# A change to a kernel

A Trainium2 kernel in Tile for eight cores. Each change is traced through the code before it is run; then its result is given, and at the end why.

## The inputs

From the reference program:

~~~python
D_MODEL = 1024
BATCH = 1
SEQ = 256
DEPTH = 1
N_MIXERS = 2
EPS = 1e-5
CONV_WIDTH = 31
CONF_INNER = D_MODEL
SSM_EXPAND = 2
D_INNER = SSM_EXPAND * D_MODEL
SSM_HEAD_DIM = 64
SSM_HEADS = D_INNER // SSM_HEAD_DIM
SSM_GROUPS = 8
SSM_STATE = 128
SSM_CONV = 4
SSD_CHUNK = 128
SSM_CONV_DIM = D_INNER + 2 * SSM_GROUPS * SSM_STATE
SSM_IN_WIDTH = 2 * D_INNER + 2 * SSM_GROUPS * SSM_STATE + SSM_HEADS
N_EXPERTS = 32
TOP_K = 4
D_FF = D_MODEL
SWIGLU_LIMIT = 7.0
SWIGLU_ALPHA = 1.702
MOE_BLOCK = 256
kernel_name = 'hybrid_conformer_mamba2_moe_adaln'
~~~

The reference program's inputs, by name, type and shape, before any split over the cores:

~~~text
x: bfloat16 [1, 256, 1024]
c: bfloat16 [1, 1024]
ada_w: bfloat16 [1, 1024, 6144]
ada_b: bfloat16 [1, 6144]
mix_norm_g: bfloat16 [1, 1024]
ffn_norm_g: bfloat16 [1, 1024]
conf_pw1_w: bfloat16 [1, 1024, 2048]
conf_pw1_b: bfloat16 [1, 2048]
conf_dw_w: bfloat16 [1, 31, 1024]
conf_dw_b: bfloat16 [1, 1024]
conf_ln_g: bfloat16 [1, 1024]
conf_ln_b: bfloat16 [1, 1024]
conf_pw2_w: bfloat16 [1, 1024, 1024]
conf_pw2_b: bfloat16 [1, 1024]
ssm_in_w: bfloat16 [0, 1024, 6176]
ssm_conv_w: bfloat16 [0, 4, 4096]
ssm_conv_b: bfloat16 [0, 4096]
ssm_dt_bias: bfloat16 [0, 32]
ssm_a_log: bfloat16 [0, 32]
ssm_d: bfloat16 [0, 32]
ssm_norm_g: bfloat16 [0, 2048]
ssm_out_w: bfloat16 [0, 2048, 1024]
router_w: bfloat16 [1, 1024, 32]
router_b: bfloat16 [1, 32]
exp_w1: bfloat16 [1, 32, 1024, 2048]
exp_b1: bfloat16 [1, 32, 2048]
exp_w2: bfloat16 [1, 32, 1024, 1024]
exp_b2: bfloat16 [1, 32, 1024]
final_norm_g: bfloat16 [1024]
~~~

## The kernel

This version passes the check below. Parts that the changes do not touch are left out, as marked.

~~~python
from concourse import mybir, bass
from concourse.dve_ops import TENSOR_MUL_SAT, TENSOR_TENSOR_REDUCE
from concourse.masks import make_identity
BF = mybir.dt.bfloat16
F32 = mybir.dt.float32
I32 = mybir.dt.int32
ACTF = mybir.ActivationFunctionType
ALU = mybir.AluOpType
AX = mybir.AxisListType
EPS = 1e-5
GROUPS = [list(range(8))]
def input_shard_spec():
    s8 = ("core_a", "core_b", "hbm")
    return {
        "ada_w": (None, None, s8),
        "ada_b": (None, s8),
        "conf_dw_w": (None, None, s8),
        "conf_dw_b": (None, s8),
        "conf_ln_g": (None, s8),
        "conf_ln_b": (None, s8),
        "conf_pw2_w": (None, s8, None),
        "exp_w1": (None, s8, None, None),
# ... lines 23 to 26 left out
def kernel(tc, ins, outs):
    nc = tc.nc
    sync_dep = mybir.DependencyInfo(mybir.DependencyClass.Sync, mybir.DependencyReason.DATA)
    nosync_dep = mybir.DependencyInfo(mybir.DependencyClass.NoSync, mybir.DependencyReason.DATA)
    stream = []
    def stream_load(dst, src, depth=4):
        d = nc.sync.dma_start(out=dst, in_=src)
        if len(stream) >= depth:
            tc.add_manual_dep(d.ins, stream[-depth].ins.name, sync_dep, reason="bounded stream")
        stream.append(d)
        return d
    def exchange(name, out_ap, in_ap, repeat=None, rearrange=None, **sizes):
        with tc.collective(replica_groups=GROUPS, shared_outs=[out_ap], sems=1, stream=name) as cc:
            (recv,) = cc.sems
            kw = {"repeat": repeat} if repeat else {"rearrange": rearrange}
            if sizes:
                kw["sizes"] = sizes
            inc = cc.remote_dma_broadcast_einops(out_ap, in_ap, remote_sem=recv, **kw)
            cc.wait_inc(recv, inc, acquire=[out_ap])
    ins = {k: v[tuple(slice(None) for _ in v.shape)] for k, v in ins.items()}
    x = ins["x"][0]
    out = outs[0][0]
    w1, w2 = ins["exp_w1"][0], ins["exp_w2"][0]
    from contextlib import ExitStack
    ordered = {mybir.EngineType.PE, mybir.EngineType.DVE, mybir.EngineType.Activation}
    with ExitStack() as es:
        es.enter_context(tc.manual_schedule(engines=ordered))
        const = es.enter_context(tc.sbuf_pool(name="const", bufs=1))
        wpool = es.enter_context(tc.sbuf_pool(name="wpool", bufs=1))
        early = tc.sbuf_pool(name="early", bufs=1)
        ep = early.__enter__()
        psE_cm = tc.psum_pool(name="psE", bufs=1)
        psE = psE_cm.__enter__()
        warm = ep.tile([128, 256], BF, name="warm")
        nc.vector.memset(warm[:], 0.0)
        rows = ep.tile([128, 128], BF, name="rows")
        nc.vector.memset(rows[:], 0.0)
        ones = const.tile([128, 128], BF, name="ones")
        nc.vector.memset(ones[:], 1.0)
        ident = const.tile([128, 128], BF, name="ident")
        make_identity(nc, ident[:])
        wtanh = ep.tile([128, 1], F32, name="wtanh")
        nc.scalar.activation(wtanh[:], warm[:, 0:1], ACTF.Tanh)
        pid_sp = nc.sync.partition_id()
        pid_dve = nc.vector.partition_id()
        c_sb = ep.tile([128, 8], BF, name="c_sb")
        nc.sync.dma_start(out=c_sb[:], in_=ins["c"][0].rearrange("(p k) -> p k", k=8))
        ada_sb = [const.tile([128, 2, 768], BF, name=f"ada{i}", tag=f"t{5 + i}") for i in range(4)]
        adav = ins["ada_w"][0].rearrange("(p k) f -> p k f", k=8)
        x_sb = const.tile([128, 2, 1024], BF, name="x_sb", tag="t3")
        for i in range(4):
# ... lines 78 to 81 left out
        th = ep.tile([128, 8], F32, name="th")
        nc.scalar.activation(th[:], c_sb[:], ACTF.Tanh, scale=0.5)
        adab = ep.tile([1, 768], BF, name="adab")
        d = nc.scalar.dma_start(out=adab[:], in_=ins["ada_b"])
        tc.add_manual_dep(d.ins, stream[-1].ins.name, nosync_dep, reason="the larger loads go first")
        nc.scalar.dma_start(out=rows[0:31, :], in_=ins["conf_dw_w"][0])
        nc.scalar.dma_start(out=rows[31:32, :], in_=ins["conf_dw_b"])
        pid_act = nc.scalar.partition_id()
        nc.scalar.dma_start(out=rows[34:36, :], in_=ins["conf_pw1_b"].rearrange("o (g c) -> (o g) c", g=2)[:, bass.ds(pid_act * 128, 128)])
        nc.gpsimd.dma_start(out=rows[36:44, :], in_=ins["mix_norm_g"].rearrange("o (k p) -> (o k) p", p=128))
        nc.gpsimd.dma_start(out=rows[44:108, :], in_=ins["exp_b1"][0].rearrange("e (j p) -> (e j) p", p=128))
        nc.gpsimd.dma_start(out=rows[32:33, :], in_=ins["conf_ln_g"])
        nc.gpsimd.dma_start(out=rows[33:34, :], in_=ins["conf_ln_b"])
        pw1 = const.tile([128, 8, 2, 128], BF, name="pw1", tag="t4")
        for g in (1, 0):
            src = ins["conf_pw1_w"][0][:, bass.ds(pid_sp * 128 + 1024 * g, 128)].rearrange("(k p) c -> p k c", p=128)
            for k in range(0, 8, 4):
                stream_load(pw1[:, k:k + 4, g, :], src[:, k:k + 4, :])
        pw2 = ep.tile([128, 1024], BF, name="pw2")
        stream_load(pw2[:], ins["conf_pw2_w"][0])
        w1t = [[None] * 4 for _ in range(4)]
        w2t = [[] for _ in range(4)]
        def load_w1(e, c):
            src = w1[e].rearrange("(k p) (g c f) -> p k g c f", p=128, g=2, c=4)
            a = wpool.tile([128, 8, 2, 256], BF, name="wp", bufs=12)
            for k in range(0, 8, 4):
                for g in range(2):
                    stream_load(a[:, k:k + 4, g, :], src[:, k:k + 4, g, c, :])
            w1t[e][c] = a
        def load_w2(e, lo, n):
            src = w2[e].rearrange("(k p) f -> p k f", p=128)
            b = wpool.tile([128, 8, n], BF, name="wp", bufs=12)
            step = 1024 // n
            for k in range(0, 8, step):
                stream_load(b[:, k:k + step, :], src[:, k:k + step, lo:lo + n])
            w2t[e].append((b, lo, n))
# ... lines 118 to 133 left out
        mhalf = const.tile([128, 1], F32, name="mhalf")
        nc.gpsimd.memset(mhalf[:], -0.5)
        FT = const.tile([128, 2, 32], BF, name="FT")
        nc.gpsimd.memset(FT[:], 0.0)
        inv32 = ep.tile([32, 128], BF, name="inv32")
        nc.gpsimd.memset(inv32[:], 1.0 / 32)
        invd = ep.tile([128, 1], BF, name="invd")
        nc.gpsimd.memset(invd[:], 1.0 / 1024)
        onesf = ep.tile([1, 32], F32, name="onesf")
        nc.gpsimd.memset(onesf[:], 1.0)
        upad = ep.tile([128, 286], BF, name="upad")
        nc.gpsimd.memset(upad[:, 0:30], 0.0)
        qrows = ep.tile([4, 3, 256], BF, name="qrows")
        for i, k in enumerate(("conf_pw2_b", "ffn_norm_g")):
            nc.gpsimd.dma_start(out=qrows[:, i, :], in_=ins[k].rearrange("o (q c) -> (o q) c", q=4))
        nc.gpsimd.dma_start(out=qrows[:, 2, :], in_=ins["final_norm_g"].rearrange("(q c) -> q c", q=4))
        rw = ep.tile([128, 8, 32], BF, name="rw")
        nc.gpsimd.dma_start(out=rw[:], in_=ins["router_w"][0].rearrange("(a p) e -> p a e", p=128))
        rb = ep.tile([1, 32], BF, name="rb")
        nc.gpsimd.dma_start(out=rb[:], in_=ins["router_b"])
        b2 = const.tile([4, 1024], BF, name="b2")
        nc.gpsimd.dma_start(out=b2[:], in_=ins["exp_b2"][0])
        tri = ep.tile([128, 128], BF, name="tri")
        nc.gpsimd.affine_select(out=tri[:], in_=ones[:], pattern=[[1, 128]], compare_op=ALU.is_gt, fill=0.0,
                                base=0, channel_multiplier=-1)
        iota = ep.tile([128, 256], F32, name="iota", tag="f2")
        nc.gpsimd.iota(iota[:], pattern=[[1, 256]], base=1, channel_multiplier=0, allow_small_or_imprecise_dtypes=True)
        iotab = ep.tile([128, 256], BF, name="iotab")
        nc.gpsimd.tensor_copy(iotab[:], iota[:])
        def keep_warm(n, tag):
            ps_w = psE.tile([128, 256], F32, name="ps_w", tag=tag)
            for _ in range(n):
                nc.tensor.matmul(ps_w[:], warm[:, 0:128], warm[:], start=True, stop=True)
        keep_warm(18, "b2")
        ca = ep.tile([128, 8], F32, name="ca")
        nc.vector.scalar_tensor_tensor(ca[:], th[:], 1.0, c_sb[:], op0=ALU.add, op1=ALU.mult)
        cab = ep.tile([128, 8, 32], BF, name="cab")
        nc.vector.tensor_scalar(cab[:], ca[:].unsqueeze(2).to_broadcast([128, 8, 32]), 0.5, None, op0=ALU.mult)
        identf = ep.tile([128, 128], F32, name="identf")
        nc.vector.tensor_copy(identf[:], ident[:])
        E4 = ep.tile([4, 128], BF, name="E4")
        nc.vector.tensor_copy(E4[:].rearrange("a (q i) -> a q i", i=32), ident[0:4, 0:4].unsqueeze(2).to_broadcast([4, 4, 32]))
        F16 = ep.tile([128, 16], F32, name="F16")
        nc.vector.tensor_reduce(F16[:], ident[:].rearrange("a (r p) -> a p r", p=16), axis=AX.X, op=ALU.add)
        for t in range(2):
            nc.vector.tensor_copy(FT[:, t, 16 * t:16 * t + 16], F16[:])
        rmask = ep.tile([128, 1], F32, name="rmask")
        nc.vector.tensor_reduce(rmask[:], ident[:, bass.ds(pid_dve * 16, 16)], axis=AX.X, op=ALU.add)
        ST = ep.tile([128, 2, 32], BF, name="ST")
        nc.vector.tensor_scalar(ST[:], FT[:], rmask[:, 0:1], None, op0=ALU.mult)
        I32s = ep.tile([128, 32], F32, name="I32s")
        nc.vector.tensor_reduce(I32s[:], ident[:].rearrange("a (q c) -> a c q", c=32), axis=AX.X, op=ALU.add)
        Ssum = const.tile([128, 128], F32, name="Ssum")
        nc.vector.tensor_scalar(Ssum[:].rearrange("a (q c) -> a q c", c=32), I32s[:].unsqueeze(1).to_broadcast([128, 4, 32]),
                                1.0 / 1024, None, op0=ALU.mult)
        ps_mod = [psE.tile([32, 384], F32, name=f"ps_mod{i}", tag=f"b{i}") for i in range(2)]
        ps_rows = psE.tile([128, 128], BF, name="ps_rows", tag="b4")
        for k in range(8):
            if k == 6:
                nc.tensor.transpose(ps_rows[:], rows[:], ident[:])
                for i in range(2):
                    nc.tensor.matmul(ps_mod[i][:], ones[0:1, 0:32], adab[:, 384 * i:384 * i + 384], start=False, stop=False)
            for i in range(2):
                nc.tensor.matmul(ps_mod[i][:], cab[:, k, :], ada_sb[k // 2][:, k % 2, 384 * i:384 * i + 384],
                                 start=(k == 0), stop=(k == 7))
        ssx = ep.tile([128, 2], F32, name="ssx")
        junk = ep.tile([128, 1024], BF, name="junk")
        junk2 = ep.tile([128, 1024], BF, name="junk2", tag="g")
# ... lines 202 to 204 left out
        rx = ep.tile([128, 2], F32, name="rx")
        nc.vector.tensor_scalar(ssx[:], ssx[:], EPS, None, op0=ALU.add)
        nc.gpsimd.tensor_tensor(rx[:], ssx[:], mhalf[:].to_broadcast([128, 2]), op=ALU.pow)
        xn = const.tile([128, 2, 1024], BF, name="xn", tag="t0")
        nc.vector.tensor_scalar(xn[:, 0, :], x_sb[:, 0, :], rx[:, 0:1], None, op0=ALU.mult)
        nc.vector.tensor_scalar(xn[:, 1, :], x_sb[:, 1, :], rx[:, 1:2], None, op0=ALU.mult)
        cols = const.tile([128, 128], F32, name="cols")
        nc.vector.tensor_copy(cols[:], ps_rows[:])
        for e in range(4):
            up_b = cols[:, 52 + 16 * e:60 + 16 * e]
            nc.gpsimd.tensor_scalar(up_b, up_b, 1.0, None, op0=ALU.add)
        hcol = ep.tile([128, 36], F32, name="hcol")
        nc.vector.tensor_scalar(hcol[:], cols[:, 0:36], 0.5, None, op0=ALU.mult)
        bgh, lgh, lbh = hcol[:, 35:36], hcol[:, 32:33], hcol[:, 33:34]
        diag = const.tile([128, 31, 128], BF, name="diag", tag="big")
        def diag_dve(lo, hi):
            for k in range(lo, hi):
                nc.vector.tensor_scalar(diag[:, k, :], ident[:], hcol[:, k:k + 1], None, op0=ALU.mult)
        def diag_pool(lo, hi):
            for k in range(lo, hi):
                nc.gpsimd.tensor_scalar(diag[:, k, :], ident[:], hcol[:, k:k + 1], None, op0=ALU.mult)
        def diag_act(lo, hi):
            for k in range(lo, hi):
                nc.scalar.activation(diag[:, k, :], ident[:], ACTF.Copy, scale=hcol[:, k:k + 1])
        xnT = const.tile([128, 8, 256], BF, name="xnT", tag="t1")
        pts = [psE.tile([128, 4, 256], BF, name="pt", tag=f"b{2 + kk}") for kk in range(2)]
        for k in range(8):
            for t in range(2):
                nc.tensor.transpose(pts[k // 4][:, k % 4, 128 * t:128 * t + 128], xn[:, t, 128 * k:128 * k + 128], ident[:])
        mod_src = ep.tile([32, 768], BF, name="mod_src")
        nc.vector.tensor_copy(mod_src[:, 0:384], ps_mod[0][:])
        nc.scalar.copy(mod_src[:, 384:768], ps_mod[1][:])
        modb = ep.tile([32, 8, 768], BF, name="modb")
        exchange("x0", modb[:], mod_src[:], repeat="R p f -> S p R f")
        modf = modb[:].rearrange("p r f -> p (r f)")
        nc.vector.tensor_copy(xnT[:, 0:4, :], pts[0][:])
        nc.scalar.copy(xnT[:, 4:8, :], pts[1][:])
        diag_act(23, 25)
        diag_dve(8, 23)
        diag_pool(25, 31)
        ps_q = [psE.tile([128, 512], F32, name=f"ps_q{i}", tag=f"b{5 + i}") for i in range(2)]
        nc.tensor.matmul(ps_q[0][:], E4[:], qrows[:, 0:2, :], start=True, stop=True)
        nc.tensor.matmul(ps_q[1][:, 0:256], E4[:], qrows[:, 2, :], start=True, stop=True)
        qb = ep.tile([128, 2, 256], F32, name="qb")
        fgq = const.tile([128, 256], F32, name="fgq")
        nc.scalar.copy(qb[:], ps_q[0][:])
        nc.scalar.copy(fgq[:], ps_q[1][:, 0:256])
        ps_f = psE.tile([128, 256], F32, name="ps_f", tag="b4")
        for q in range(4):
            for t in range(2):
                nc.tensor.matmul(ps_f[32 * q:32 * q + 32, :], ST[:, t, :], x_sb[:, t, 256 * q:256 * q + 256],
                                 start=(t == 0), stop=False, tile_position=(0, 32 * q), skip_group_check=True)
        keep_warm(12, "b0")
        ps_mix = psE.tile([128, 512], F32, name="ps_mix", tag="b7")
        ps_col = ps_mix[:, 256:280]
        for n in range(16):
            nc.tensor.matmul(ps_col[:, n:n + 1], modf[:, 128 * n:128 * n + 128], inv32[:, 0:1], start=True, stop=True)
        for n in range(8):
            nc.tensor.matmul(ps_col[:, 16 + n:17 + n], modf[:, 3072 + 128 * n:3200 + 128 * n], inv32[:, 0:1], start=True, stop=True)
        scol = ep.tile([128, 8], F32, name="scol")
        nc.vector.scalar_tensor_tensor(scol[:], ps_col[:, 8:16], 1.0, cols[:, 36:44], op0=ALU.add, op1=ALU.mult)
        shcol = ep.tile([128, 16], F32, name="shcol")
        nc.vector.tensor_copy(shcol[:, 0:8], ps_col[:, 0:8])
        hT = const.tile([128, 8, 256], BF, name="hT", tag="t2")
        for k in range(8):
            if k not in (2, 5, 7):
                nc.vector.tensor_scalar(hT[:, k, :], xnT[:, k, :], scol[:, k:k + 1], shcol[:, k:k + 1], op0=ALU.mult, op1=ALU.add)
            else:
                nc.scalar.activation(hT[:, k, :], xnT[:, k, :], ACTF.Identity, scale=scol[:, k:k + 1], bias=shcol[:, k:k + 1])
        keep_warm(4, "b6")
        ps_ag = [psE.tile([128, 256], F32, name=f"ps_ag{i}", tag=f"b{i}") for i in range(2)]
        for k in range(8):
            for g in (1, 0):
                nc.tensor.matmul(ps_ag[g][:], pw1[:, k, g, :], hT[:, k, :], start=(k == 0), stop=(k == 7))
        nc.vector.tensor_copy(shcol[:, 8:16], ps_col[:, 16:24])
        tg = ep.tile([128, 256], F32, name="tg", tag="f0")
        nc.scalar.activation(tg[:], ps_ag[1][:], ACTF.Tanh, scale=0.5, bias=bgh)
        av = ep.tile([128, 256], F32, name="av", tag="f1")
        nc.vector.tensor_scalar(av[:], ps_ag[0][:], cols[:, 34:35], None, op0=ALU.add)
        nc.vector.scalar_tensor_tensor(upad[:, 30:286], tg[:], 1.0, av[:], op0=ALU.add, op1=ALU.mult)
        ps_m = [psE.tile([128, 2, 256], F32, name=f"ps_m{i}", tag=f"b{5 + i}") for i in range(2)]
        for v, base in enumerate((2048, 3072, 4096)):
            for q in range(4):
                nc.tensor.matmul(ps_m[v // 2][32 * q:32 * q + 32, v % 2, :], inv32[:, 0:32],
                                 modf[:, base + 256 * q:base + 256 * q + 256], start=True, stop=True,
                                 tile_position=(0, 32 * q), skip_group_check=True)
        keep_warm(5, "b3")
        mq = ep.tile([128, 3, 256], F32, name="mq")
        nc.scalar.copy(mq[:, 0:2, :], ps_m[0][:])
        nc.scalar.copy(mq[:, 2, :], ps_m[1][:, 0, :])
        g1q, sh2q, sc2q = (mq[:, i, :] for i in range(3))
        ps_cv = psE.tile([128, 256], F32, name="ps_cv", tag="b2")
        for k in range(8, 31):
            nc.tensor.matmul(ps_cv[:], diag[:, k, :], upad[:, k:k + 256], start=(k == 8), stop=(k == 30))
        acc = [ep.tile([128, 256], F32, name=f"acc{i}", tag=t) for i, t in enumerate(("f0", "f1"))]
        nc.vector.tensor_scalar(acc[0][:], upad[:, 0:256], hcol[:, 0:1], cols[:, 31:32], op0=ALU.mult, op1=ALU.add)
        for k in range(1, 8):
            nc.vector.scalar_tensor_tensor(acc[k % 2][:], upad[:, k:k + 256], hcol[:, k:k + 1], acc[(k + 1) % 2][:],
                                           op0=ALU.mult, op1=ALU.add)
        u = ep.tile([128, 256], BF, name="u")
        usq = ep.tile([128, 256], BF, name="usq")
        nc.vector.tensor_tensor(u[:], ps_cv[:], acc[1][:], op=ALU.add)
        nc.vector.tensor_tensor(usq[:], u[:], u[:], op=ALU.mult)
        g2r = ep.tile([4, 1024], F32, name="g2r")
        g2c = const.tile([128, 8], F32, name="g2c")
        ps_g2c = ps_mix[:, 352:360]
        for n in range(8):
            nc.tensor.matmul(ps_g2c[:, n:n + 1], modf[:, 5120 + 128 * n:5248 + 128 * n], inv32[:, 0:1], start=True, stop=True)
        pw2g = ep.tile([128, 1024], BF, name="pw2g", tag="g")
        def gate_rows(h):
            ps_g1 = psE.tile([128, 512], F32, name="ps_g1", tag="b5")
            nc.tensor.matmul(ps_g1[:], inv32[:], modf[:, 2048 + 512 * h:2560 + 512 * h], start=True, stop=True)
            ps_g2 = psE.tile([4, 512], F32, name="ps_g2", tag="b6")
            nc.tensor.matmul(ps_g2[:], inv32[:, 0:4], modf[:, 5120 + 512 * h:5632 + 512 * h], start=True, stop=True)
            return ps_g1, ps_g2
        def gate_rows_out(h, ps_g1, ps_g2):
            nc.vector.scalar_tensor_tensor(pw2g[:, 512 * h:512 * h + 512], ps_g1[:], 0.5, pw2[:, 512 * h:512 * h + 512],
                                           op0=ALU.mult, op1=ALU.mult)
            nc.scalar.copy(g2r[:, 512 * h:512 * h + 512], ps_g2[:])
        gr = gate_rows(0)
        ps_st = psE.tile([128, 4], F32, name="ps_st", tag="b3")
# ... lines 326 to 328 left out
        st_src = ep.tile([128, 4], F32, name="st_src")
        nc.vector.tensor_copy(st_src[:], ps_st[:])
        st_all = ep.tile([128, 8, 4], F32, name="st_all")
        exchange("x1", st_all[:], st_src[:], repeat="R p f -> S p R f")
        ps_uT = psE.tile([128, 2, 128], BF, name="ps_uT", tag="b1")
        for t in range(2):
            nc.tensor.transpose(ps_uT[:, t, :], u[:, 128 * t:128 * t + 128], ident[:])
        rwf = ep.tile([128, 8, 32], F32, name="rwf")
        nc.vector.tensor_copy(rwf[:], rw[:])
        rbf = ep.tile([1, 32], F32, name="rbf")
        nc.vector.tensor_copy(rbf[:], rb[:])
        sh2b = ep.tile([128, 8, 32], F32, name="sh2b")
        nc.vector.tensor_copy(sh2b[:], shcol[:, 8:16].unsqueeze(2).to_broadcast([128, 8, 32]))
        a2q = ep.tile([128, 256], F32, name="a2q")
        nc.vector.scalar_tensor_tensor(a2q[:], sc2q, 1.0, qb[:, 1, :], op0=ALU.add, op1=ALU.mult)
        xb = ep.tile([128, 256], F32, name="xb", tag="f3")
        nc.vector.tensor_tensor(xb[:], g1q, qb[:, 0, :], op=ALU.mult)
        gate_rows_out(0, *gr)
        gr = gate_rows(1)
        gate_rows_out(1, *gr)
        nc.scalar.copy(g2c[:], ps_g2c)
        ps_C = ps_mix[0:32, 288:320]
        nc.tensor.matmul(ps_C, onesf[:], rbf[:], start=True, stop=False)
        for k in range(8):
            nc.tensor.matmul(ps_C, sh2b[:, k, :], rwf[:, k, :], start=False, stop=(k == 7))
        Crow = ep.tile([32, 32], F32, name="Crow")
        nc.scalar.copy(Crow[:], ps_C)
        xbh = ep.tile([128, 2, 256], BF, name="xbh", tag="f0")
        nc.scalar.copy(xbh[:, 0, :], xb[:])
        keep_warm(8, "b3")
        mv = ep.tile([128, 4], F32, name="mv")
        nc.vector.tensor_reduce(mv[:], st_all[:].rearrange("p r v -> p v r"), axis=AX.X, op=ALU.add)
        nvar = ep.tile([128, 2], F32, name="nvar")
        nc.vector.scalar_tensor_tensor(nvar[:], mv[:, 0:2], -1.0, mv[:, 0:2], op0=ALU.mult, op1=ALU.mult)
        var = ep.tile([128, 2], F32, name="var")
        nc.vector.scalar_tensor_tensor(var[:], nvar[:], EPS, mv[:, 2:4], op0=ALU.add, op1=ALU.add)
        rstd = ep.tile([128, 2], F32, name="rstd")
        nc.vector.tensor_scalar(var[:], var[:], EPS, None, op0=ALU.max)
        nc.gpsimd.tensor_tensor(rstd[:], var[:], mhalf[:].to_broadcast([128, 2]), op=ALU.pow)
        un = ep.tile([128, 2, 128], BF, name="un")
        ps_un = [psE.tile([128, 256], BF, name=f"ps_un{i}", tag=f"b{2 - 2 * i}") for i in range(2)]
        for t in range(2):
            nc.vector.tensor_scalar(un[:, t, :], ps_uT[:, t, :], mv[:, t:t + 1], rstd[:, t:t + 1], op0=ALU.subtract, op1=ALU.mult)
            for i in range(2):
                nc.tensor.transpose(ps_un[i][:, 128 * t:128 * t + 128], un[:, t, :], ident[:])
        keep_warm(5, "b3")
        tz = ep.tile([128, 256], F32, name="tz", tag="f1")
        nc.scalar.activation(tz[:], ps_un[0][:], ACTF.Tanh, scale=lgh, bias=lbh)
        z = ep.tile([128, 256], F32, name="z", tag="f4")
        nc.vector.tensor_scalar(z[:], ps_un[1][:], cols[:, 32:33], cols[:, 33:34], op0=ALU.mult, op1=ALU.add)
        vT = ep.tile([128, 256], BF, name="vT")
        nc.vector.scalar_tensor_tensor(vT[:], tz[:], 1.0, z[:], op0=ALU.add, op1=ALU.mult)
        nc.vector.tensor_tensor(xbh[:, 1, :], xb[:], xbh[:, 0, :], op=ALU.subtract)
        yp = const.tile([128, 2, 1024], BF, name="yp", tag="t0")
        for t in range(2):
            for h in range(2):
                ps_y = psE.tile([128, 512], F32, name="ps_y", tag=f"b{2 * t + h}")
# ... lines 386 to 388 left out
                else:
                    nc.scalar.copy(yp[:, t, 512 * h:512 * h + 512], ps_y[:])
        yr = const.tile([128, 2, 1024], BF, name="yr", tag="big")
        exchange("x2", yr[:], yp[:], rearrange="R (S p) t f -> S (R p) t f", S=8, p=16)
        for v in range(2):
            nc.tensor.matmul(ps_f[:], ident[:], xbh[:, v, :], start=False, stop=False, skip_group_check=True)
        act = [const.tile([128, 8, 256], BF, name="act0", tag="t2")]
        b2g = const.tile([4, 1024], BF, name="b2g")
        nc.vector.tensor_tensor(b2g[:], b2[:], g2r[:], op=ALU.mult)
        keep_warm(28, "b0")
        for q in range(4):
            for t in range(2):
                nc.tensor.matmul(ps_f[32 * q:32 * q + 32, :], FT[:, t, :], yr[:, t, 256 * q:256 * q + 256],
                                 start=False, stop=(t == 1), tile_position=(0, 32 * q), skip_group_check=True)
        xa = ep.tile([128, 256], F32, name="xa", tag="f1")
        nc.vector.tensor_tensor(xa[:], ps_f[:], a2q[:], op=ALU.mult)
        ss1 = ep.tile([128, 1], F32, name="ss1")
        nc.scalar.activation(junk[:, 0:256], ps_f[:], ACTF.Square, accum_out=ss1[:])
        ps_s = psE.tile([128, 1], F32, name="ps_s", tag="b5")
        ps_t = psE.tile([128, 2, 128], F32, name="ps_t", tag="b6")
# ... lines 409 to 411 left out
        xaT = ep.tile([128, 2, 128], F32, name="xaT", tag="f2")
        nc.vector.tensor_copy(xaT[:], ps_t[:])
        ms1 = ep.tile([128, 1], F32, name="ms1")
        nc.vector.tensor_scalar(ms1[:], ps_s[:], EPS, None, op0=ALU.add)
        r1 = ep.tile([128, 1], F32, name="r1")
        nc.gpsimd.tensor_tensor(r1[:], ms1[:], mhalf[:], op=ALU.pow)
        ps_l = ps_mix[0:32, 320:352]
        for q in range(4):
            for h in range(2):
                nc.tensor.matmul(ps_l, xaT[:, h, 32 * q:32 * q + 32], rwf[:, 2 * q + h, :], start=(q == 0 and h == 0),
                                 stop=(q == 3 and h == 1))
        keep_warm(16, "b0")
        lg = ep.tile([32, 32], F32, name="lg")
        nc.vector.scalar_tensor_tensor(lg[:], ps_l, r1[0:32, 0:1], Crow[:], op0=ALU.mult, op1=ALU.add)
        m8 = ep.tile([32, 8], F32, name="m8")
        nc.vector.max(m8[:], lg[:])
        nm = ep.tile([32, 1], F32, name="nm")
        nc.vector.tensor_scalar(nm[:], m8[:, 0:1], -1.0, None, op0=ALU.mult)
        ex = ep.tile([32, 32], F32, name="ex")
        nc.scalar.activation(ex[:], lg[:], ACTF.Exp, bias=nm[:])
        h2b = ep.tile([128, 256], BF, name="h2b")
        nc.vector.scalar_tensor_tensor(h2b[:], xa[:], r1[:, 0:1], sh2q, op0=ALU.mult, op1=ALU.add)
        gt = ep.tile([32, 32], F32, name="gt")
        gsum = ep.tile([32, 1], F32, name="gsum")
        nc.vector.scalar_tensor_tensor(gt[:], lg[:], m8[:, 3:4], ex[:], op0=ALU.is_ge, op1=ALU.mult, accum_out=gsum[:])
        nc.vector.reciprocal(gsum[:], gsum[:])
        gn = ep.tile([32, 32], F32, name="gn")
        nc.vector.tensor_scalar(gn[:], gt[:], gsum[:, 0:1], None, op0=ALU.mult)
        g4 = ep.tile([128, 2, 4], F32, name="g4")
        h2 = const.tile([128, 2, 1024], BF, name="h2", tag="t1")
        h2s = ep.tile([32, 1024], BF, name="h2s")
        for q in range(4):
            if q % 2 == 0:
                nc.vector.tensor_copy(h2s[:, 256 * q:256 * q + 256], h2b[32 * q:32 * q + 32, :])
            else:
                nc.scalar.copy(h2s[:, 256 * q:256 * q + 256], h2b[32 * q:32 * q + 32, :])
        exchange("x4", g4[:], gn[:], rearrange="R (t p) (S e) -> S (R p) t e", t=2, p=16, S=8, e=4)
        exchange("x3", h2[:], h2s[:], repeat="R (t p) f -> S (R p) t f", t=2, p=16)
        x1h = const.tile([128, 256], BF, name="x1h")
        nc.scalar.copy(x1h[:], ps_f[:])
        x1l = const.tile([128, 256], BF, name="x1l")
        nc.vector.tensor_tensor(x1l[:], ps_f[:], x1h[:], op=ALU.subtract)
        mk = ep.tile([128, 2, 4], BF, name="mk")
        nc.vector.tensor_scalar(mk[:], g4[:], 0.0, None, op0=ALU.is_gt)
        ps_c = psE.tile([1, 4], F32, name="ps_c", tag="b6")
        nc.tensor.matmul(ps_c[:], ones[:, 0:1], mk[:, 0, :], start=True, stop=False)
        nc.tensor.matmul(ps_c[:], ones[:, 0:1], mk[:, 1, :], start=False, stop=True)
        ps_k = psE.tile([128, 2, 4], F32, name="ps_k", tag="b5")
        nc.tensor.matmul(ps_k[:, 0, :], tri[:], mk[:, 0, :], start=True, stop=True)
        nc.tensor.matmul(ps_k[:, 1, :], ones[:], mk[:, 0, :], start=True, stop=False)
        nc.tensor.matmul(ps_k[:, 1, :], tri[:], mk[:, 1, :], start=False, stop=True)
        cnt = const.tile([1, 4], I32, name="cnt")
        nc.vector.tensor_scalar(cnt[:], ps_c[:], 16.0, None, op0=ALU.max)
        rk = ep.tile([128, 2, 4], F32, name="rk")
        nc.vector.scalar_tensor_tensor(rk[:], ps_k[:], 1.0, mk[:], op0=ALU.add, op1=ALU.mult)
        P = const.tile([128, 4, 2, 256], BF, name="P", tag="t4")
        PG = const.tile([128, 4, 2, 256], BF, name="PG", tag="t3")
        def select(e):
            for t in range(2):
                nc.vector.tensor_scalar(P[:, e, t, :], iotab[:], rk[:, t, e:e + 1], None, op0=ALU.is_equal)
        select(0)
        big = ep.tile([1, 4], F32, name="big")
        nc.vector.tensor_scalar(big[:], ps_c[:], 128.5, None, op0=ALU.is_gt)
        ext = const.tile([1, 9], I32, name="ext")
        nc.vector.tensor_scalar(ext[:, 0:4], big[:], 511.0, 1.0, op0=ALU.mult, op1=ALU.add)
        nc.vector.tensor_scalar(ext[:, 4:5], big[:, 3:4], 255.0, 1.0, op0=ALU.mult, op1=ALU.add)
        nc.vector.tensor_scalar(ext[:, 5:9], big[:], 127.0, 1.0, op0=ALU.mult, op1=ALU.add)
        gh = ep.tile([128, 2, 4], F32, name="gh")
        nc.vector.tensor_scalar(gh[:], g4[:], 0.5, None, op0=ALU.mult)
        for e in range(4):
            for t in range(2):
                nc.gpsimd.tensor_scalar(PG[:, e, t, :], iotab[:], rk[:, t, e:e + 1], gh[:, t, e:e + 1],
                                        op0=ALU.is_equal, op1=ALU.mult)
        why = "a count over 256 tokens is at most 256 and is clamped from below"
        free = {}
        def load(eng, src, top):
            return nc.values_load_multi_w_load_instructions(src, engines=[eng.engine], min_val=1, max_val=top,
                                                            skip_runtime_bounds_check_because=why)[1]
        def shape(eng, pattern):
            n = free.get(eng.engine, 0)
            free[eng.engine] = n + 1
            r = eng.shape_register(n)
            return r, eng.move_shape([r], [pattern])
# ... lines 495 to 502 left out
        def after(inst, rm):
            tc.add_manual_dep(inst.ins, rm[1].ins.name, nosync_dep, reason="shape register")
            return inst
        def S(ap, rm):
            return ap.shape_from_register(rm[0])
        g4T = const.tile([4, 256], BF, name="g4T")
        xg = [const.tile([128, 8, 256], BF, name=f"xg{e}", tag=f"t{5 + e}") for e in range(4)]
        act.append(const.tile([128, 8, 256], BF, name="act1", tag="t0"))
        swi = const.tile([128, 6, 2, 256], BF, name="swi", tag="big")
# ... lines 512 to 514 left out
        po = [[psM.tile([128, 512], F32, name=f"po{t}{h}") for h in range(2)] for t in range(2)]
        def gather(e, k2):
            ps_g = psM.tile([128, 2, 256], F32, name="py" if e < 2 else "pg", bufs=2)
            for j in range(2):
                k = 2 * k2 + j
                for t in range(2):
                    after(nc.tensor.matmul(S(ps_g[:, j, :], pe_n[e]), h2[:, t, 128 * k:128 * k + 128],
                                           S(P[:, e, t, :], pe_n[e]), start=(t == 0), stop=(t == 1)), pe_n[e])
            if k2 % 2 == 0:
                after(nc.vector.tensor_copy(S(xg[e][:, 2 * k2:2 * k2 + 2, :], dv_2[e]), S(ps_g[:], dv_2[e])), dv_2[e])
            else:
                after(nc.scalar.activation(S(xg[e][:, 2 * k2:2 * k2 + 2, :], ac_2[e]), S(ps_g[:], ac_2[e]), ACTF.Copy), ac_2[e])
        def scatter_matrices(e):
            ps_p = psM.tile([128, 2, 256], BF, name="py", bufs=2)
            for m in range(2):
                for t in range(2):
                    nc.tensor.transpose(ps_p[:, m, 128 * t:128 * t + 128], PG[:, e, t, 128 * m:128 * m + 128], ident[:])
            nc.scalar.copy(pgt[:, e, :, :], ps_p[:])
        pending = []
        def finish_act():
            while pending:
                pending.pop(0)()
        def w1_piece(e, c):
            i = c % 2
            for gu in range(2):
                pg = psM.tile([128, 2, 256], F32, name="pg", bufs=2)
# ... lines 541 to 554 left out
            def rest():
                lim = 3.0e38
                after(nc.vector.tensor_scalar(S(up[i], dv_2[e]), S(up[i], dv_2[e]), 8.0, -6.0,
                                              op0=ALU.min, op1=ALU.max), dv_2[e])
                after(nc.vector.tensor_scalar(S(tm[i], dv_2[e]), S(tm[i], dv_2[e]), 1.0, None, op0=ALU.add), dv_2[e])
                for jj in range(2):
                    after(nc.vector.custom_op(TENSOR_MUL_SAT, out=S(gm[i][:, jj, :], dv_n[e]), in0=S(gm[i][:, jj, :], dv_n[e]),
                                              in1=S(up[i][:, jj, :], dv_n[e]), s0=lim, s1=-lim), dv_n[e])
                for jj in range(2):
                    after(nc.vector.custom_op(TENSOR_MUL_SAT, out=S(act[e % 2][:, 2 * c + jj, :], dv_n[e]),
                                              in0=S(gm[i][:, jj, :], dv_n[e]), in1=S(tm[i][:, jj, :], dv_n[e]),
                                              s0=lim, s1=-lim), dv_n[e])
            pending.append(rest)
        ny = [0, 0]
        def w2_piece(e, i):
# ... lines 570 to 574 left out
            for d2 in range(n // 256):
                py = psM.tile([128, 2, 256], F32, name="py", bufs=2)
# ... lines 577 to 591 left out
            def turn():
                s0, s1 = y0[ny[1] % 2], y1[ny[1] % 2]
                ny[1] += 1
                pt = psM.tile([128, 2, 512], BF, name="py", bufs=2)
# ... lines 596 to 606 left out
                def combine():
                    for t in range(2):
                        dst = po[t][h]
                        nc.tensor.matmul(dst[:, o:o + n], pgt[:, e, 0, 128 * t:128 * t + 128], s0[:, 0:n], start=False,
                                         stop=False, skip_group_check=True)
                        after(nc.tensor.matmul(S(dst[:, o:o + n], pe_m[rm]), pgt[:, e, 1, 128 * t:128 * t + 128], S(s1[:, 0:n], pe_m[rm]),
                                               start=False, stop=(e == 3), skip_group_check=True), pe_m[rm])
# ... lines 614 to 626 left out
        ps_gt = psM.tile([4, 256], F32, name="py", bufs=2)
# ... lines 628 to 635 left out
        y1 = [late.tile([128, 512], BF, name=f"y1{i}") for i in range(2)]
        y0 = [late.tile([128, 512], BF, name=f"y0{i}") for i in range(2)]
        yT = [late.tile([128, 2, 256], BF, name=f"yT{i}") for i in range(4)]
        for b in yT + y1:
            nc.gpsimd.memset(b[:], 0.0)
        pgt = late.tile([128, 4, 2, 256], BF, name="pgt")
# ... lines 642 to 673 left out
        def send(i):
            _, lo, n = w2t[3][i]
            h, o = lo // 512, lo % 512
            ob = late.tile([128, 2, n], BF, name=f"osb{i}")
            nc.vector.tensor_copy(ob[:, 0, :], po[0][h][:, o:o + n])
            nc.scalar.copy(ob[:, 1, :], po[1][h][:, o:o + n])
            rv = late.tile([128, 2, n], BF, name=f"orv{i}")
            exchange(f"x5{i}", rv[:], ob[:], rearrange="R (S p) t f -> S (R p) t f", S=8, p=16)
            orv.append(rv)
# ... lines 683 to 695 left out
        ps_o = psM.tile([128, 256], F32, name="pg", bufs=2)
        nc.tensor.matmul(ps_o[:], ident[:], x1h[:], start=True, stop=False, skip_group_check=True)
        nc.tensor.matmul(ps_o[:], ident[:], x1l[:], start=False, stop=False, skip_group_check=True)
        ss2 = late.tile([128, 1], F32, name="ss2")
        xf = late.tile([128, 256], F32, name="xf")
        jk = late.tile([128, 256], BF, name="jk")
# ... lines 702 to 711 left out
        ps_s2 = psM.tile([128, 1], F32, name="py", bufs=2)
        nc.tensor.matmul(ps_s2[:], Ssum[:], ss2[:], start=True, stop=True)
        ms2 = late.tile([128, 1], F32, name="ms2")
        nc.vector.tensor_scalar(ms2[:], ps_s2[:], EPS, None, op0=ALU.add)
        r2 = late.tile([128, 1], F32, name="r2")
        nc.gpsimd.tensor_tensor(r2[:], ms2[:], mhalf[:], op=ALU.pow)
        fin = late.tile([32, 1024], BF, name="fin")
# ... lines 719 to 724 left out
        fall = late.tile([128, 2, 1024], BF, name="fall")
# ... lines 726 to 728 left out
~~~

## The check

Each version is built for the chip and then run in the instruction-level simulator with its race detector on. The run must end, and the outputs must be finite and agree with the reference within bounds. A version can fail by a data race, a semaphore race, a deadlock, NaN or inf, wrong values, a read of memory that it has not written, or a refusal by the build. The simulator fills memory that was never written with NaN and refuses most reads of bytes that still belong to an earlier tile. Tile gives a tile its slot at its first write; tiles of one tag take their slots in the order in which the code first writes them, while other ready work may be reordered; a deadlock over slots is found when the kernel is built.

## Change 1, to the kernel above

~~~diff
--- before.py
+++ after.py
@@ -82,16 +82,15 @@
         th = ep.tile([128, 8], F32, name="th")
         nc.scalar.activation(th[:], c_sb[:], ACTF.Tanh, scale=0.5)
         adab = ep.tile([1, 768], BF, name="adab")
-        d = nc.scalar.dma_start(out=adab[:], in_=ins["ada_b"])
-        tc.add_manual_dep(d.ins, stream[-1].ins.name, nosync_dep, reason="the larger loads go first")
         nc.scalar.dma_start(out=rows[0:31, :], in_=ins["conf_dw_w"][0])
-        nc.scalar.dma_start(out=rows[31:32, :], in_=ins["conf_dw_b"])
-        pid_act = nc.scalar.partition_id()
-        nc.scalar.dma_start(out=rows[34:36, :], in_=ins["conf_pw1_b"].rearrange("o (g c) -> (o g) c", g=2)[:, bass.ds(pid_act * 128, 128)])
+        nc.gpsimd.dma_start(out=adab[:], in_=ins["ada_b"])
         nc.gpsimd.dma_start(out=rows[36:44, :], in_=ins["mix_norm_g"].rearrange("o (k p) -> (o k) p", p=128))
         nc.gpsimd.dma_start(out=rows[44:108, :], in_=ins["exp_b1"][0].rearrange("e (j p) -> (e j) p", p=128))
         nc.gpsimd.dma_start(out=rows[32:33, :], in_=ins["conf_ln_g"])
         nc.gpsimd.dma_start(out=rows[33:34, :], in_=ins["conf_ln_b"])
+        nc.gpsimd.dma_start(out=rows[31:32, :], in_=ins["conf_dw_b"])
+        pb = ep.tile([2, 128], BF, name="pb")
+        nc.sync.dma_start(out=pb[:], in_=ins["conf_pw1_b"].rearrange("o (g c) -> (o g) c", g=2)[:, bass.ds(pid_sp * 128, 128)])
         pw1 = const.tile([128, 8, 2, 128], BF, name="pw1", tag="t4")
         for g in (1, 0):
             src = ins["conf_pw1_w"][0][:, bass.ds(pid_sp * 128 + 1024 * g, 128)].rearrange("(k p) c -> p k c", p=128)
@@ -146,13 +145,9 @@
         qrows = ep.tile([4, 3, 256], BF, name="qrows")
         for i, k in enumerate(("conf_pw2_b", "ffn_norm_g")):
             nc.gpsimd.dma_start(out=qrows[:, i, :], in_=ins[k].rearrange("o (q c) -> (o q) c", q=4))
-        nc.gpsimd.dma_start(out=qrows[:, 2, :], in_=ins["final_norm_g"].rearrange("(q c) -> q c", q=4))
         rw = ep.tile([128, 8, 32], BF, name="rw")
-        nc.gpsimd.dma_start(out=rw[:], in_=ins["router_w"][0].rearrange("(a p) e -> p a e", p=128))
         rb = ep.tile([1, 32], BF, name="rb")
-        nc.gpsimd.dma_start(out=rb[:], in_=ins["router_b"])
         b2 = const.tile([4, 1024], BF, name="b2")
-        nc.gpsimd.dma_start(out=b2[:], in_=ins["exp_b2"][0])
         tri = ep.tile([128, 128], BF, name="tri")
         nc.gpsimd.affine_select(out=tri[:], in_=ones[:], pattern=[[1, 128]], compare_op=ALU.is_gt, fill=0.0,
                                 base=0, channel_multiplier=-1)
@@ -190,7 +185,6 @@
         ps_rows = psE.tile([128, 128], BF, name="ps_rows", tag="b4")
         for k in range(8):
             if k == 6:
-                nc.tensor.transpose(ps_rows[:], rows[:], ident[:])
                 for i in range(2):
                     nc.tensor.matmul(ps_mod[i][:], ones[0:1, 0:32], adab[:, 384 * i:384 * i + 384], start=False, stop=False)
             for i in range(2):
@@ -208,14 +202,6 @@
         xn = const.tile([128, 2, 1024], BF, name="xn", tag="t0")
         nc.vector.tensor_scalar(xn[:, 0, :], x_sb[:, 0, :], rx[:, 0:1], None, op0=ALU.mult)
         nc.vector.tensor_scalar(xn[:, 1, :], x_sb[:, 1, :], rx[:, 1:2], None, op0=ALU.mult)
-        cols = const.tile([128, 128], F32, name="cols")
-        nc.vector.tensor_copy(cols[:], ps_rows[:])
-        for e in range(4):
-            up_b = cols[:, 52 + 16 * e:60 + 16 * e]
-            nc.gpsimd.tensor_scalar(up_b, up_b, 1.0, None, op0=ALU.add)
-        hcol = ep.tile([128, 36], F32, name="hcol")
-        nc.vector.tensor_scalar(hcol[:], cols[:, 0:36], 0.5, None, op0=ALU.mult)
-        bgh, lgh, lbh = hcol[:, 35:36], hcol[:, 32:33], hcol[:, 33:34]
         diag = const.tile([128, 31, 128], BF, name="diag", tag="big")
         def diag_dve(lo, hi):
             for k in range(lo, hi):
@@ -231,6 +217,12 @@
         for k in range(8):
             for t in range(2):
                 nc.tensor.transpose(pts[k // 4][:, k % 4, 128 * t:128 * t + 128], xn[:, t, 128 * k:128 * k + 128], ident[:])
+        nc.tensor.transpose(ps_rows[:], rows[:], ident[:])
+        ps_mix = psE.tile([128, 512], F32, name="ps_mix", tag="b7")
+        ps_pb = ps_mix[:, 360:362]
+        pbc = ep.tile([128, 2], F32, name="pbc")
+        pbh = ep.tile([128, 2], F32, name="pbh")
+        bgh = pbh[:, 1:2]
         mod_src = ep.tile([32, 768], BF, name="mod_src")
         nc.vector.tensor_copy(mod_src[:, 0:384], ps_mod[0][:])
         nc.scalar.copy(mod_src[:, 384:768], ps_mod[1][:])
@@ -239,30 +231,45 @@
         modf = modb[:].rearrange("p r f -> p (r f)")
         nc.vector.tensor_copy(xnT[:, 0:4, :], pts[0][:])
         nc.scalar.copy(xnT[:, 4:8, :], pts[1][:])
+        cols = const.tile([128, 128], F32, name="cols")
+        nc.vector.tensor_copy(cols[:], ps_rows[:])
+        for e in range(4):
+            up_b = cols[:, 52 + 16 * e:60 + 16 * e]
+            nc.gpsimd.tensor_scalar(up_b, up_b, 1.0, None, op0=ALU.add)
+        hcol = ep.tile([128, 36], F32, name="hcol")
+        nc.vector.tensor_scalar(hcol[:], cols[:, 0:36], 0.5, None, op0=ALU.mult)
+        lgh, lbh = hcol[:, 32:33], hcol[:, 33:34]
         diag_act(23, 25)
-        diag_dve(8, 23)
+        diag_dve(8, 20)
+        diag_dve(20, 23)
         diag_pool(25, 31)
-        ps_q = [psE.tile([128, 512], F32, name=f"ps_q{i}", tag=f"b{5 + i}") for i in range(2)]
-        nc.tensor.matmul(ps_q[0][:], E4[:], qrows[:, 0:2, :], start=True, stop=True)
-        nc.tensor.matmul(ps_q[1][:, 0:256], E4[:], qrows[:, 2, :], start=True, stop=True)
+        nc.tensor.matmul(ps_pb, pb[:], ident[0:2, 0:2], start=True, stop=True)
+        ps_q0 = psE.tile([128, 512], F32, name="ps_q0", tag="b5")
+        nc.tensor.matmul(ps_q0[:], E4[:], qrows[:, 0:2, :], start=True, stop=True)
         qb = ep.tile([128, 2, 256], F32, name="qb")
         fgq = const.tile([128, 256], F32, name="fgq")
-        nc.scalar.copy(qb[:], ps_q[0][:])
-        nc.scalar.copy(fgq[:], ps_q[1][:, 0:256])
+        nc.scalar.copy(qb[:], ps_q0[:])
         ps_f = psE.tile([128, 256], F32, name="ps_f", tag="b4")
         for q in range(4):
             for t in range(2):
                 nc.tensor.matmul(ps_f[32 * q:32 * q + 32, :], ST[:, t, :], x_sb[:, t, 256 * q:256 * q + 256],
                                  start=(t == 0), stop=False, tile_position=(0, 32 * q), skip_group_check=True)
         keep_warm(12, "b0")
-        ps_mix = psE.tile([128, 512], F32, name="ps_mix", tag="b7")
         ps_col = ps_mix[:, 256:280]
         for n in range(16):
             nc.tensor.matmul(ps_col[:, n:n + 1], modf[:, 128 * n:128 * n + 128], inv32[:, 0:1], start=True, stop=True)
         for n in range(8):
             nc.tensor.matmul(ps_col[:, 16 + n:17 + n], modf[:, 3072 + 128 * n:3200 + 128 * n], inv32[:, 0:1], start=True, stop=True)
         scol = ep.tile([128, 8], F32, name="scol")
-        nc.vector.scalar_tensor_tensor(scol[:], ps_col[:, 8:16], 1.0, cols[:, 36:44], op0=ALU.add, op1=ALU.mult)
+        scol_op = nc.vector.scalar_tensor_tensor(scol[:], ps_col[:, 8:16], 1.0, cols[:, 36:44], op0=ALU.add, op1=ALU.mult)
+        late_d = nc.gpsimd.dma_start(out=qrows[:, 2, :], in_=ins["final_norm_g"].rearrange("(q c) -> q c", q=4))
+        tc.add_manual_dep(late_d.ins, scol_op.ins.name, sync_dep, reason="the exchange goes first")
+        late_d = nc.gpsimd.dma_start(out=rw[:], in_=ins["router_w"][0].rearrange("(a p) e -> p a e", p=128))
+        tc.add_manual_dep(late_d.ins, scol_op.ins.name, sync_dep, reason="the exchange goes first")
+        late_d = nc.gpsimd.dma_start(out=rb[:], in_=ins["router_b"])
+        tc.add_manual_dep(late_d.ins, scol_op.ins.name, sync_dep, reason="the exchange goes first")
+        late_d = nc.gpsimd.dma_start(out=b2[:], in_=ins["exp_b2"][0])
+        tc.add_manual_dep(late_d.ins, scol_op.ins.name, sync_dep, reason="the exchange goes first")
         shcol = ep.tile([128, 16], F32, name="shcol")
         nc.vector.tensor_copy(shcol[:, 0:8], ps_col[:, 0:8])
         hT = const.tile([128, 8, 256], BF, name="hT", tag="t2")
@@ -277,10 +284,12 @@
             for g in (1, 0):
                 nc.tensor.matmul(ps_ag[g][:], pw1[:, k, g, :], hT[:, k, :], start=(k == 0), stop=(k == 7))
         nc.vector.tensor_copy(shcol[:, 8:16], ps_col[:, 16:24])
+        nc.vector.tensor_scalar(pbc[:], ps_pb, 1.0, None, op0=ALU.mult)
+        nc.vector.tensor_scalar(pbh[:], ps_pb, 0.5, None, op0=ALU.mult)
         tg = ep.tile([128, 256], F32, name="tg", tag="f0")
         nc.scalar.activation(tg[:], ps_ag[1][:], ACTF.Tanh, scale=0.5, bias=bgh)
         av = ep.tile([128, 256], F32, name="av", tag="f1")
-        nc.vector.tensor_scalar(av[:], ps_ag[0][:], cols[:, 34:35], None, op0=ALU.add)
+        nc.vector.tensor_scalar(av[:], ps_ag[0][:], pbc[:, 0:1], None, op0=ALU.add)
         nc.vector.scalar_tensor_tensor(upad[:, 30:286], tg[:], 1.0, av[:], op0=ALU.add, op1=ALU.mult)
         ps_m = [psE.tile([128, 2, 256], F32, name=f"ps_m{i}", tag=f"b{5 + i}") for i in range(2)]
         for v, base in enumerate((2048, 3072, 4096)):
@@ -333,28 +342,10 @@
         ps_uT = psE.tile([128, 2, 128], BF, name="ps_uT", tag="b1")
         for t in range(2):
             nc.tensor.transpose(ps_uT[:, t, :], u[:, 128 * t:128 * t + 128], ident[:])
-        rwf = ep.tile([128, 8, 32], F32, name="rwf")
-        nc.vector.tensor_copy(rwf[:], rw[:])
-        rbf = ep.tile([1, 32], F32, name="rbf")
-        nc.vector.tensor_copy(rbf[:], rb[:])
-        sh2b = ep.tile([128, 8, 32], F32, name="sh2b")
-        nc.vector.tensor_copy(sh2b[:], shcol[:, 8:16].unsqueeze(2).to_broadcast([128, 8, 32]))
-        a2q = ep.tile([128, 256], F32, name="a2q")
-        nc.vector.scalar_tensor_tensor(a2q[:], sc2q, 1.0, qb[:, 1, :], op0=ALU.add, op1=ALU.mult)
-        xb = ep.tile([128, 256], F32, name="xb", tag="f3")
-        nc.vector.tensor_tensor(xb[:], g1q, qb[:, 0, :], op=ALU.mult)
         gate_rows_out(0, *gr)
         gr = gate_rows(1)
         gate_rows_out(1, *gr)
         nc.scalar.copy(g2c[:], ps_g2c)
-        ps_C = ps_mix[0:32, 288:320]
-        nc.tensor.matmul(ps_C, onesf[:], rbf[:], start=True, stop=False)
-        for k in range(8):
-            nc.tensor.matmul(ps_C, sh2b[:, k, :], rwf[:, k, :], start=False, stop=(k == 7))
-        Crow = ep.tile([32, 32], F32, name="Crow")
-        nc.scalar.copy(Crow[:], ps_C)
-        xbh = ep.tile([128, 2, 256], BF, name="xbh", tag="f0")
-        nc.scalar.copy(xbh[:, 0, :], xb[:])
         keep_warm(8, "b3")
         mv = ep.tile([128, 4], F32, name="mv")
         nc.vector.tensor_reduce(mv[:], st_all[:].rearrange("p r v -> p v r"), axis=AX.X, op=ALU.add)
@@ -378,7 +369,6 @@
         nc.vector.tensor_scalar(z[:], ps_un[1][:], cols[:, 32:33], cols[:, 33:34], op0=ALU.mult, op1=ALU.add)
         vT = ep.tile([128, 256], BF, name="vT")
         nc.vector.scalar_tensor_tensor(vT[:], tz[:], 1.0, z[:], op0=ALU.add, op1=ALU.mult)
-        nc.vector.tensor_tensor(xbh[:, 1, :], xb[:], xbh[:, 0, :], op=ALU.subtract)
         yp = const.tile([128, 2, 1024], BF, name="yp", tag="t0")
         for t in range(2):
             for h in range(2):
@@ -390,12 +380,33 @@
                     nc.scalar.copy(yp[:, t, 512 * h:512 * h + 512], ps_y[:])
         yr = const.tile([128, 2, 1024], BF, name="yr", tag="big")
         exchange("x2", yr[:], yp[:], rearrange="R (S p) t f -> S (R p) t f", S=8, p=16)
+        a2q = ep.tile([128, 256], F32, name="a2q")
+        nc.vector.scalar_tensor_tensor(a2q[:], sc2q, 1.0, qb[:, 1, :], op0=ALU.add, op1=ALU.mult)
+        xb = ep.tile([128, 256], F32, name="xb", tag="f3")
+        nc.vector.tensor_tensor(xb[:], g1q, qb[:, 0, :], op=ALU.mult)
+        xbh = ep.tile([128, 2, 256], BF, name="xbh", tag="f0")
+        nc.scalar.copy(xbh[:, 0, :], xb[:])
+        nc.vector.tensor_tensor(xbh[:, 1, :], xb[:], xbh[:, 0, :], op=ALU.subtract)
+        rwf = ep.tile([128, 8, 32], F32, name="rwf")
+        nc.vector.tensor_copy(rwf[:], rw[:])
+        rbf = ep.tile([1, 32], F32, name="rbf")
+        nc.vector.tensor_copy(rbf[:], rb[:])
+        sh2b = ep.tile([128, 8, 32], F32, name="sh2b")
+        nc.vector.tensor_copy(sh2b[:], shcol[:, 8:16].unsqueeze(2).to_broadcast([128, 8, 32]))
         for v in range(2):
             nc.tensor.matmul(ps_f[:], ident[:], xbh[:, v, :], start=False, stop=False, skip_group_check=True)
         act = [const.tile([128, 8, 256], BF, name="act0", tag="t2")]
         b2g = const.tile([4, 1024], BF, name="b2g")
-        nc.vector.tensor_tensor(b2g[:], b2[:], g2r[:], op=ALU.mult)
-        keep_warm(28, "b0")
+        ps_C = ps_mix[0:32, 288:320]
+        nc.tensor.matmul(ps_C, onesf[:], rbf[:], start=True, stop=False)
+        for k in range(8):
+            nc.tensor.matmul(ps_C, sh2b[:, k, :], rwf[:, k, :], start=False, stop=(k == 7))
+        Crow = ep.tile([32, 32], F32, name="Crow")
+        nc.scalar.copy(Crow[:], ps_C)
+        ps_q1 = psE.tile([128, 256], F32, name="ps_q1", tag="b5")
+        nc.tensor.matmul(ps_q1[:], E4[:], qrows[:, 2, :], start=True, stop=True)
+        nc.scalar.copy(fgq[:], ps_q1[:])
+        keep_warm(18, "b0")
         for q in range(4):
             for t in range(2):
                 nc.tensor.matmul(ps_f[32 * q:32 * q + 32, :], FT[:, t, :], yr[:, t, 256 * q:256 * q + 256],
@@ -451,6 +462,7 @@
         nc.scalar.copy(x1h[:], ps_f[:])
         x1l = const.tile([128, 256], BF, name="x1l")
         nc.vector.tensor_tensor(x1l[:], ps_f[:], x1h[:], op=ALU.subtract)
+        nc.vector.tensor_tensor(b2g[:], b2[:], g2r[:], op=ALU.mult)
         mk = ep.tile([128, 2, 4], BF, name="mk")
         nc.vector.tensor_scalar(mk[:], g4[:], 0.0, None, op0=ALU.is_gt)
         ps_c = psE.tile([1, 4], F32, name="ps_c", tag="b6")
~~~

### Trace

**Step 1. Hunks in order.**
- H1 (loads): `adab` and `rows[31:32]` move to the Pool queue. The `adab` ordering dependency and `pid_act` go. `rows[34:36]` loses its DMA. New tile `pb` [2, 128] is loaded on SP.
- H2: four Pool DMAs (`qrows[:, 2, :]`, `rw`, `rb`, `b2`) leave this place.
- H3 to H5: the `ps_rows` transpose (b4), `cols` and `hcol` move later. `ps_mix` (b7) is created earlier with `ps_pb = ps_mix[:, 360:362]`. `pbc`, `pbh` are new; `bgh = pbh[:, 1:2]`.
- H6: `diag_dve` is split 8..20 and 20..23. The `ps_pb` matmul is added. `ps_q` loses its b6 half. The four DMAs return behind `scol_op`.
- H7: `pbc`, `pbh` are filled from `ps_pb`; `av` uses `pbc`.
- H8, H9: `rwf`, `rbf`, `sh2b`, `a2q`, `xb`, `ps_C`, `Crow`, `xbh` leave.
- H10: they return after exchange x2, with `ps_q1` (b5) and `fgq`; `keep_warm` 28 becomes 18.
- H11: the `b2g` multiply moves after `x1l`.

**Step 2. Are `rows[34:36]` read unwritten?** `nc.vector.memset(rows[:], 0.0)` writes all 128 rows, so the transpose reads zeros there and `cols[:, 34:36]` is 0. The printed readers of those columns were `cols[:, 34:35]` in `av` and `hcol[:, 35:36]` as `bgh`; both are replaced. The other DMAs fill rows 0..30, 31, 32, 33, 36..43 and 44..107, each once. `cols[:, 31:32]` still holds `conf_dw_b`.

**Step 3. Is `pb` the right data?** The source views 2048 values as two rows of 1024 and takes `pid_sp * 128`; `pid_sp` is read on `nc.sync`, the engine that issues the DMA. Core 3 takes 384..511 of each row. The matmul has stationary `pb` [2, 128] and moving `ident[0:2, 0:2]`, all bf16 starting at partition 0, with output [128, 2] fp32. The skill page "TensorE: Matmul & The Clock Gate" gives `lhsT.T @ rhs`, so column 0 is row 0 (value half) and column 1 is the gate half. `pbc[:, 0:1]` replaces the old column 34. `pbh[:, 1:2]` is 0.5 times the gate bias, as the old `hcol[:, 35:36]` was. The values agree.

**Step 4. Does a later `start=True` in bank b7 destroy `ps_pb`?** Columns in that bank are 256..279 (`ps_col`), 288..319 (`ps_C`), 320..351 (`ps_l`), 352..359 (`ps_g2c`) and 360..361. None overlap. `ps_pb` is written first, then 24 single `ps_col` matmuls, each with start. The Trainium skill's PSUM page says `first_mm` clears the bits of the whole bank but not its data, and `ps_pb` never accumulates again. Its values stand until DVE reads them for `pbc` and `pbh`. The next PE write to b7 after those reads is `ps_g2c`; both accesses go through the single tile `ps_mix`, whose same-bank accesses by two engines Tile serializes.

**Step 5. Is the `ps_C` group cut by another start?** It opens with `onesf` × `rbf` and adds k = 0, 1, ..., 7. PE is in the `ordered` set, and the lines between hold no other b7 matmul. `ps_l` starts only after `ps_C` has closed. The moved group stays whole.

**Step 6. Does any moved PSUM tile deadlock over its slot?**
- b4: `ps_rows`, then `ps_f`. `ps_f` needs the `cols` copy, which follows `mod_src[:, 0:384]` and `xnT[:, 0:4]` on DVE. Their sources are `ps_mod` and `pts`, written by PE before `ps_rows`. ACT's `diag_act` waits for `hcol`, also earlier on DVE. No loop.
- b5: `ps_q0`, `ps_m0`, `ps_g1` twice, `ps_q1`, `ps_s`, `ps_k`. Before `ps_q1`, the second `ps_g1` is drained by `gate_rows_out(1, *gr)`, far earlier on DVE. `ps_s` follows the ACT copy to `fgq`; that copy needs only `ps_q1`.
- b6 merely loses a tenant.
- b7's first tenant is `ps_mix`, as before; no printed earlier tile carries that tag.

**Step 7. Do the delayed Pool DMAs form a cycle?** `scol_op` needs `ps_col` (PE, after x0) and `cols`. The four DMAs wait for it. Printed Pool work needed to reach it includes `rx` and the x0 send, both earlier in code and neither reading these tiles. First readers are `rwf` and `rbf` (`rw`, `rb`) and the `ps_q1` matmul, after x2, and `b2g` later still. Could Pool work needed by `scol` be queued behind these DMAs? Every item `scol` depends on precedes the DMAs in the code, and the DMAs are not ready until `scol` is ordered. The argument order of `add_manual_dep(late_d.ins, scol_op.ins.name, ...)` matches `stream_load`, where the new instruction waits on the older name.

**Step 8. Is `qrows` read half-written?** `ps_q0` takes `qrows[:, 0:2, :]`, written by the two early DMAs in the loop. Slice 2 is written after `scol` and read only by `ps_q1`. The two writes touch different bytes, and the RAW edge for slice 2 is traced since the DMA precedes the matmul in the code.

**Step 9. Rotating SBUF tags.** f0: `tg`, `acc0`, `xbh`. `acc0` is last read by the k = 7 tap on DVE, long before `xbh[:, 0, :]` is written by ACT. f1: `av`, `acc1`, `tz`, `xa`, unmoved. f3 has `xb` only. In x2's shadow: DVE `xb`, ACT `xbh[:, 0]`, DVE `xbh[:, 1]`, PE two identity matmuls; a chain without a return edge. `a2q` and `xb` read `mq` and `qb`, which have tags of their own and are not rewritten. "big": `diag`, `yr`, `swi` keep that order.

**Step 10. The sum in `ps_f`.** The quadrant matmuls start it, then x2's shadow adds `xbh`, then `FT` adds `yr`. The additions between, `ps_C` in b7, `ps_q1` in b5 and `keep_warm(18, "b0")`, lie in other banks, so no start clears b4's bits.

**Step 11. Remaining places.**
- The diagonals: DVE 8..19 and 20..22, ACT 23..24, Pool 25..30. All of 8..30 is covered once, and the PE conv reads k = 8..30.
- `b2g` reads `b2` and `g2r` while `ep` is still in use (`mk` comes next); no printed reader of `b2g` precedes the multiply, and readers in left-out lines are not guessed at.
- `cnt`, `P`, `PG` are untouched. `adab` is needed at k == 6, and its DMA dependency is the traced RAW.
- `pid_act` and `d` have no later printed user. SBUF growth is `pb` 256 bytes plus two 8-byte tiles before padding; the total cannot be formed.
- Each of `pbc`, `pbh` has one PSUM input, legal on VectorE. No Pool instruction takes PSUM.

**Step 12. Weighing.** No fault followed from the printed lines. The riskiest new access is the late DVE read of `ps_pb` after 24 starts in its bank; it is closed by the disjoint slice `ps_mix[:, 360:362]` and by the rule that a start clears bits, not data. Next is the Pool queue wait on `scol_op`, closed by the readers all coming after x2. The forecast is a pass, with remaining risk in left-out lines and in space.

Verdict before the run: it passes the check (chance of passing: 87 in 100).

### Result

The version passed the check.

## Why change 1 passed

A near version read memory that it had not written, or went out of bounds:

~~~text
concourse.bass_interp.WorkerFailure: Worker process crashed during simulation: 1 (exit code 1), 2 (exit code 1), 3 (exit code 1), 4 (exit code 1), 5 (exit code 1), 6 (exit code 1), 7 (exit code 1), 8 (exit code 1)
Worker 1 raised RuntimeError: Attempt to read data for psum tensor ps_mix_394 (id: 7) accessed memory that's uninitialized
(The other workers' errors are in this exception's `raised`, and on stderr.)
~~~

From that version to this one:

~~~diff
--- before.py
+++ after.py
@@ -242,6 +242,4 @@
         diag_act(23, 25)
         diag_dve(8, 20)
-        nc.vector.tensor_scalar(pbc[:], ps_pb, 1.0, None, op0=ALU.mult)
-        nc.vector.tensor_scalar(pbh[:], ps_pb, 0.5, None, op0=ALU.mult)
         diag_dve(20, 23)
         diag_pool(25, 31)
@@ -287,4 +285,6 @@
                 nc.tensor.matmul(ps_ag[g][:], pw1[:, k, g, :], hT[:, k, :], start=(k == 0), stop=(k == 7))
         nc.vector.tensor_copy(shcol[:, 8:16], ps_col[:, 16:24])
+        nc.vector.tensor_scalar(pbc[:], ps_pb, 1.0, None, op0=ALU.mult)
+        nc.vector.tensor_scalar(pbh[:], ps_pb, 0.5, None, op0=ALU.mult)
         tg = ep.tile([128, 256], F32, name="tg", tag="f0")
         nc.scalar.activation(tg[:], ps_ag[1][:], ACTF.Tanh, scale=0.5, bias=bgh)
~~~

The place most likely to break is the pair of DVE reads of `ps_pb`. The tile `ps_mix` exists early, but columns 360 and 361 get their first write from `nc.tensor.matmul(ps_pb, pb[:], ident[0:2, 0:2], start=True, stop=True)`, which the code places after `diag_pool(25, 31)`. In this version `pbc` and `pbh` are filled after `nc.vector.tensor_copy(shcol[:, 8:16], ps_col[:, 16:24])`, so the matmul precedes them in the code and Tile records a read after a write.

The near version had the two reads between `diag_dve(8, 20)` and `diag_dve(20, 23)`, ahead of that matmul. With no earlier writer there was nothing for them to wait on, and the message names it: the read of `ps_mix_394` "accessed memory that's uninitialized". The two versions differ only in where these two lines stand, so they are the reads meant.

The deciding rule comes from the code order and the message: the read after write that Tile records reaches back only to writes already traced. Afterwards the 24 `ps_col` matmuls start groups in the same bank; by the PSUM page a start clears bits in that bank, not data, so the two columns survive.

On a chip. No chip run of this version is shown, and a pass in the simulator leaves that open.

The trace in hindsight. The forecast was right. Step 4 decided it: "`ps_pb` is written first", then the `ps_col` matmuls, and its values "stand until DVE reads them". That is the order the near version lacked, though the trace named bank clearing, not a read ahead of the write, as the main risk.

Step 9 holds on a recount: the k = 7 tap writes `acc[1]` and reads `acc[0]`, so "`acc0` is last read by the k = 7 tap" is right. Step 7's list of the Pool work needed to reach `scol_op` is too short: it leaves out, among others, the memset of `inv32`, which the `ps_col` matmuls read, and the Pool-queue loads of `rows[36:44]` and `adab`. These also stand before the four DMAs in the code and read none of their tiles, so the step's conclusion holds.

Step 11 left the space total and unseen readers of `b2g` open; the pass settles both for the check.

To carry over. When a small matmul and the reads of its PSUM slice are moved in a reordering, check that the matmul stands before those reads in the code: a tile created earlier supplies no data, and a read traced before its writer does not wait for that writer.
